# A change to a kernel

A Trainium2 kernel in Tile. Each change is traced through the code before it is run; then its result is given, and at the end why.

## The inputs

From the reference program:

~~~python
D_MODEL = 1024
BATCH = 1
SEQ = 1024
DEPTH = 2
HEAD_DIM = 64
GRID_W = 64
NA_HEADS = 4
SW_HEADS = 6
SW_KV_HEADS = 2
AX_HEADS = 6
AX_KV_HEADS = 2
MIX_WIDTH = (NA_HEADS + SW_HEADS + AX_HEADS) * HEAD_DIM
NA_WIN_ROWS = 8
NA_WIN_COLS = 16
SW_RADIUS = 128
BLOCK = 128
T5_BUCKETS = 32
T5_MAX_DIST = 128
ROPE_THETA = 10000.0
FFN_HIDDEN = ((8 * D_MODEL + 3 * 256 - 1) // (3 * 256)) * 256
IN_SPLITS = (NA_HEADS * HEAD_DIM, NA_HEADS * HEAD_DIM, NA_HEADS * HEAD_DIM,
             SW_HEADS * HEAD_DIM, SW_KV_HEADS * HEAD_DIM, SW_KV_HEADS * HEAD_DIM,
             AX_HEADS * HEAD_DIM, AX_KV_HEADS * HEAD_DIM, AX_KV_HEADS * HEAD_DIM)
IN_WIDTH = sum(IN_SPLITS)
GROUP_WIDTHS = (NA_HEADS * HEAD_DIM, SW_HEADS * HEAD_DIM, AX_HEADS * HEAD_DIM)
EPS = 1e-6
NEG_INF = -1e30
kernel_name = "hybrid_parallel_heads_encoder"
_drawn_inputs = setup_inputs
def setup_inputs(seed: int = 0) -> dict:
    key = jax.random.key(seed)
    ks = jax.random.split(key, 18)
    D = D_MODEL
    L = DEPTH
    F = FFN_HIDDEN
    def nrm(k, shape, scale):
        return jax.random.normal(k, shape, jnp.float32) * scale
    return {
        "x": nrm(ks[0], (BATCH, SEQ, D), 1.0),
        "c": nrm(ks[1], (BATCH, D), 1.0),
        "w_mod": nrm(ks[2], (L, D, 6 * D), 0.5 * D ** -0.5),
        "b_mod": nrm(ks[3], (L, 6 * D), 0.01),
        "g_attn": 1.0 + nrm(ks[4], (L, D), 0.01),
        "w_in": nrm(ks[5], (L, D, IN_WIDTH), D ** -0.5),
        "rpb_na": nrm(ks[6], (L, NA_HEADS, 2 * NA_WIN_ROWS - 1, 2 * NA_WIN_COLS - 1), 0.1),
        "sink_sw": nrm(ks[7], (L, SW_HEADS), 0.5),
        "t5_table": nrm(ks[8], (T5_BUCKETS, SW_HEADS), 0.1),
        "gq_ax": 1.0 + nrm(ks[9], (L, HEAD_DIM), 0.01),
        "gk_ax": 1.0 + nrm(ks[10], (L, HEAD_DIM), 0.01),
        "g_group": 1.0 + nrm(ks[11], (L, MIX_WIDTH), 0.01),
        "w_o": nrm(ks[12], (L, MIX_WIDTH, D), MIX_WIDTH ** -0.5),
        "g_ffn": 1.0 + nrm(ks[13], (L, D), 0.01),
        "w_gu": nrm(ks[14], (L, D, 2 * F), D ** -0.5),
        "w_down": nrm(ks[15], (L, F, D), F ** -0.5),
        "g_final": 1.0 + nrm(ks[16], (D,), 0.01),
    }
def setup_inputs(seed=0):
    import zlib
    import numpy as np
    out = dict(_drawn_inputs(seed))
    spreads = {}
    factors = {'g_attn': 8.0,
     'rpb_na': 6.647,
     'sink_sw': 8.0,
     't5_table': 7.348,
     'gq_ax': 8.0,
     'gk_ax': 8.0,
     'g_group': 8.0,
     'g_ffn': 8.0,
     'g_final': 5.791}
    for name, (base, spread) in spreads.items():
        noise = np.random.default_rng([zlib.crc32(name.encode()), seed]).standard_normal(out[name].shape)
        drawn = base * np.exp(spread * noise) if base else spread * noise
        out[name] = __import__('jax').numpy.asarray(drawn.astype(out[name].dtype))
    for name, factor in factors.items():
        out[name] = (out[name] * factor).astype(out[name].dtype)
    return out
~~~

## The kernel

This version passes the check below. Parts that the changes do not touch are left out, as marked.

~~~python
from contextlib import ExitStack
import numpy as np
import concourse.bass as bass
from concourse import mybir
from concourse._compat import with_exitstack
from concourse.masks import make_identity
F32 = mybir.dt.float32
F32R = mybir.dt.float32r
AF = mybir.ActivationFunctionType
ALU = mybir.AluOpType
AX = mybir.AxisListType
PSUM = bass.MemoryType.PSUM
DRAM = bass.MemoryType.DRAM
P = 128
D = 1024
S = 1024
KC = D // P
H = 512
FF = 2816
NF = FF // P
EPS = 1e-6
# ... lines 22 to 29 stand in the diff
    return ap.to_broadcast(shape)
# ... lines 31 to 37 stand in the diff
            kw["space"] = space
            if space == PSUM:
                kw.pop("side")
        cm = tc.tile_pool(**kw)
        p = cm.__enter__()
        return cm, p
    def close(cm):
        cm.__exit__(None, None, None)
    cp = ctx.enter_context(tc.tile_pool(name="const", bufs=1))
    wp = ctx.enter_context(tc.tile_pool(name="weights", bufs=1))
    dp = ctx.enter_context(tc.tile_pool(name="dram", bufs=1, space=DRAM))
    ident = cp.tile([P, P], F32, name="ident")
# ... lines 50 to 52 left out
    ones = cp.tile([P, 1], F32, name="ones")
    dve.memset(ones, 1.0)
    epst = cp.tile([P, 1], F32, name="epst")
    dve.memset(epst, EPS)
    condT = cp.tile([P, KC], F32, name="condT")
# ... lines 58 to 61 left out
    xd = dp.tile([P, KC, S], F32, name="xd")
    qkd = dp.tile([8, 2, 2, 64, S], F32, name="qkd")
    zAd = dp.tile([4, P, 23, 64], F32, name="zAd")
    skA = [dp.tile([64, 1860], F32, name=f"skA{l}") for l in range(2)]
    skB = dp.tile([6, P, 512], F32, name="skB")
    biasB = dp.tile([6, P, 384], F32, name="biasB")
    def stage():
        return wp.tile([P, 1024], F32, name="wst", tag="wst", bufs=2)
    def parts(t, a):
        return t if a == 1 else t.rearrange("p (a b) -> p a b", a=a)
    def split_tile(st, a=1, hl=None, eng=None):
        pl, tag, bufs = hl or (wp, "whl", 8)
        hi = pl.tile([P, 1024], F32R, name="whi", tag=tag, bufs=bufs)
        lo = pl.tile([P, 1024], F32R, name="wlo", tag=tag, bufs=bufs)
        act.copy(hi, st)
        (eng or pool).tensor_tensor(out=lo, in0=st, in1=f32(hi), op=ALU.subtract)
        return parts(hi, a), parts(lo, a)
    def split_w(src, a=1, hl=None, eng=None):
        st = stage()
        for dst, s in src(parts(st, a)):
            sp.dma_start(dst, s)
        return split_tile(st, a, hl, eng)
    def w_in_src(l, cols, kp):
        def src(v):
            rows = A["w_in"][l, 2 * kp * P : (2 * kp + 2) * P, :]
            rows = rows.rearrange("(k p) n -> p k n", p=P)
            o = 0
            for a, b in cols:
                yield v[:, :, o : o + b - a], rows[:, :, a:b]
                o += b - a
        return src
    C_COLS = [(1408, 1920)]
    V_COLS = [(512, 768), (1280, 1408), (1920, 2048)]
# ... lines 95 to 98 left out
    def w_rows(w, r0, hl=None):
        return split_w(lambda v: [(v, w[r0 : r0 + P, :])], 1, hl)
    def mm3(ps, ah, al, bh, bl, first, last):
        pe.matmul(ps, ah, bh, start=first, stop=False)
        pe.matmul(ps, al, bh, start=False, stop=False)
        pe.matmul(ps, ah, bl, start=False, stop=last)
    def mod_finish(l, g, ps, cols=slice(0, 8)):
# ... lines 106 to 117 left out
    def mod_step(l, g, k, acc, shared):
        st = (
            wp.tile([P, 1024], F32, name="wmt", tag="whl", bufs=8) if shared else stage()
        )
        sp.dma_start(st, A["w_mod"][l, k * P : (k + 1) * P, g * 1024 : (g + 1) * 1024])
        ck = condT[:, k : k + 1]
        if k == 0:
            dve.tensor_scalar(out=acc, in0=st, scalar1=ck, scalar2=None, op0=ALU.mult)
        else:
            dve.scalar_tensor_tensor(
                out=acc, in0=st, scalar=ck, in1=acc, op0=ALU.mult, op1=ALU.add
            )
    def mod_columns(l, g, acc, psp, tag="mm"):
        ps = psp.tile([P, 512], F32, name="ps_mod", tag=tag)
        for n in range(8):
            pe.matmul(
                ps[:, n : n + 1], acc[:, n * P : (n + 1) * P], ones, start=True, stop=True
            )
        mod_finish(l, g, ps[:, 0:8])
    def acc_tile():
# ... lines 138 to 156 stand in the diff
        for n in range(KC):
            if n == 0:
                act.activation(ssq, xt[:, n, c], AF.Square)
                continue
            sq = ntp.tile([P, H], F32, name="sq", tag="sq", bufs=2)
            act.activation(sq, xt[:, n, c], AF.Square)
            (eng or dve).tensor_tensor(out=ssq, in0=ssq, in1=sq, op=ALU.add)
        return ssq
    def rstd_cols(ssqs, width, nt, sp_, psp, tag="mm"):
        ps = psp.tile([P, 512], F32, name="ps_st", tag=tag)
        for j in range(nt):
            for i, s in enumerate(ssqs):
                pe.matmul(
                    ps[:, j : j + 1],
                    s[:, j * P : (j + 1) * P],
                    ones,
                    start=(i == 0),
                    stop=(i == len(ssqs) - 1),
                )
        r = sp_.tile([P, 8], F32, name="rstd", tag="rstd", bufs=2)
        act.activation(r[:, :nt], ps[:, :nt], AF.Sqrt, bias=epst, scale=1.0 / width)
        dve.reciprocal(r[:, :nt], r[:, :nt])
        return r
    def spread(r, j0, psp, tag="mm"):
        ps = psp.tile([P, 512], F32, name="ps_r", tag=tag)
        for j in range(4):
            pe.transpose(
                ps[:, j * P : (j + 1) * P], bc(r[:, j0 + j : j0 + j + 1], [P, P]), ident
            )
        return ps
    def h_chunk(ntp, rows, xt, half, n, l, o, sh0, hh, hl, on_pool):
        c = slice(half * H, (half + 1) * H)
        t = ntp.tile([P, H], F32, name="nt", tag="nt", bufs=3)
        sh = mods[l][:, sh0 + n : sh0 + n + 1]
        dve.scalar_tensor_tensor(
            out=t, in0=xt[:, n, c], scalar=gsc[l][:, o + n : o + n + 1], in1=rows,
            op0=ALU.mult, op1=ALU.mult,
        )
        act.activation(hh[:, n, c], t, AF.Identity, bias=sh)
        if on_pool:
            pool.tensor_scalar(
                out=t, in0=t, scalar1=1.0, scalar2=sh, op0=ALU.mult, op1=ALU.add
            )
            pool.tensor_tensor(out=hl[:, n, c], in0=t, in1=f32(hh[:, n, c]), op=ALU.subtract)
        else:
            dve.scalar_tensor_tensor(
                out=hl[:, n, c], in0=t, scalar=sh, in1=f32(hh[:, n, c]),
                op0=ALU.add, op1=ALU.subtract,
            )
    def norm_h(ntp, psp, xt, half, l, o, sh0, hh, hl):
        ssq = square_sum(ntp, xt, half)
        rows = spread(rstd_cols([ssq], D, 4, ntp, psp), 0, psp)
        for n in range(KC):
            h_chunk(ntp, rows, xt, half, n, l, o, sh0, hh, hl, n % 2)
    ps_cm, psl = open_pool("ps0", bufs=8, space=PSUM)
    x_cm, xp = open_pool("x", side="left")
    xt = xp.tile([P, KC, S], F32, name="xt")
    h_cm, hp = open_pool("h", side="right")
# ... lines 215 to 293 stand in the diff
            mm3(
# ... lines 295 to 306 stand in the diff
        sp.dma_start(
            skA[l], bc(A["rpb_na"][l].rearrange("h i d -> (h i d)")[None, :], [64, 1860])
        )
    close(st_cm)
    for l in range(2):
        last_layer = l == 1
# ... lines 313 to 341 stand in the diff
            ts_ = slice(t * P, (t + 1) * P)
            ps = psl.tile([P, 512], F32, name="ps_c", tag="mm")
            for k in range(KC):
# ... lines 345 to 361 stand in the diff
                out=q,
                in0=ps.rearrange("p (h d) -> p h d", h=8),
                in1=bc(r8[:, :, None], [P, 8, 64]),
# ... lines 365 to 372 stand in the diff
            q5 = q.rearrange("p h (a b f) -> p h a b f", a=2, b=2)
            t5_ = t2.rearrange("p h (a b f) -> p h a b f", a=2, b=2)
            s4 = cst[:, 1, :].rearrange("p (a b f) -> p a b f", a=2, b=2)
            for b in range(2):
                pool.tensor_tensor(
                    out=t5_[:, :, :, b, :],
                    in0=q5[:, :, :, 1 - b, :],
# ... lines 380 to 398 stand in the diff
            for g in range(2):
                pq = psl.tile([P, 4, P], F32R, name="pq", tag="mm")
                for i in range(4):
# ... lines 402 to 419 stand in the diff
            for k in range(KC):
                wh, wl = wV[k // 2]
                mm3(ps, hh[:, k, ts_], hl[:, k, ts_], wh[:, k % 2], wl[:, k % 2], k == 0, k == 7)
            return ps
        def v_split(t, ps):
            p3 = ps.rearrange("p (h d) -> p h d", h=8)
            act.copy(vs[:, t, :, 0:64], p3)
# ... lines 427 to 438 stand in the diff
            oneh = ct.tile([32, 512], F32R, name="oneh")
# ... lines 440 to 487 stand in the diff
                    z[hf * 64 : hf * 64 + 64],
                    bass.AP(
                        tensor=skA[l].tensor,
                        offset=skA[l].offset + 15 + h * 465 + 31 * (1 - hf),
                        ap=[[1859, 64], [31, 14], [1, 64]],
                    ),
                )
# ... lines 495 to 527 stand in the diff
        y_cm, yp = open_pool("y", side="right")
        y = yp.tile([P, 8, S], F32, name="y")
        at_cm, atp = open_pool("att", side="right")
        psS_cm, psS = open_pool("psS", bufs=2, space=PSUM)
        psT_cm, psT = open_pool("psT", bufs=PS_T, space=PSUM)
        psV_cm, psV = open_pool("psV", bufs=4 - PS_T, space=PSUM)
        edge = [
            atp.tile([P, 2, 2, 256], F32R, name="edge", tag="edge", bufs=2) for _ in range(2)
# ... lines 536 to 564 left out
        class Pair:
            def __init__(self, row, vh, p):
                self.row, self.vh, self.p = row, vh, p
                self.rs = rs_tile()
# ... lines 569 to 585 left out
            def combine(self):
                r0 = (self.row % 2) * 64
                o0 = 64 - r0
                half = self.p // 2
                t = atp.tile([P, H], F32, name="cmb", tag="cmb", bufs=1)
                act.copy(t[r0 : r0 + 64], self.pvt[o0 : o0 + 64])
                dve.tensor_tensor(
                    out=y[r0 : r0 + 64, self.row // 2, half * H : (half + 1) * H],
                    in0=self.pvt[r0 : r0 + 64],
                    in1=t[r0 : r0 + 64],
                    op=ALU.add,
                )
        open_pv = [None]
# ... lines 599 to 606 stand in the diff
                j = 2 * self.p + c
                s = psS.tile([P, 1024], F32, name="sC", tag="S")
                for kb in range(2):
                    ks = slice(kb * 512, (kb + 1) * 512)
# ... lines 611 to 624 left out
            def turn(self, c):
# ... lines 626 to 628 left out
                for kb in range(2):
                    T = t_tile()
                    for i in range(4):
                        kc = kb * 4 + i
                        pe.transpose(T[:, i, :], self.pr[c][:, kc * P : (kc + 1) * P], ident)
                    split_pt(T, self.pt[kb][0][:, :, cc], self.pt[kb][1][:, :, cc])
            def pv(self, part):
                self.products(
                    [
                        (kb * 4 + i, self.pt[kb][0][:, i, :], self.pt[kb][1][:, i, :])
                        for kb in range(2)
                        for i in range(4)
# ... lines 641 to 661 stand in the diff
            def __init__(self, h, p, head):
                super().__init__(h, h, p)
                self.hd = head
                self.inner = p in (1, 2)
                self.pr = [None, None]
            def qk(self, c):
                rs, z, j = self.rs, self.hd.z, 2 * self.p + c
                s = psS.tile([P, 2, 512], F32, name="sA", tag="S")
                pr = self.pr[c] = pr_tile()
                if self.inner:
                    k0 = P * (j - 2)
                    parts = [(s[:, 0, :288], k0, 288), (s[:, 1, :288], k0 + 288, 288)]
# ... lines 674 to 679 left out
                else:
                    parts = [(s[:, 0, :], 0 if self.p == 0 else 512, 512)]
# ... lines 682 to 695 left out
                act.activation(
                    pw, pw, AF.Exp, bias=rs[:, c : c + 1], scale=-1.0,
                    accum_out=rs[:, 2 + c : 3 + c],
# ... lines 699 to 701 left out
            def turn(self, c):
# ... lines 703 to 712 left out
                if c and self.inner:
# ... lines 714 to 716 left out
                    pe.transpose(T[:, 1, :], self.pr[1][:, 512:640], ident)
# ... lines 718 to 720 left out
            def pv(self, part):
                k0 = {0: 0, 1: 1, 2: 3, 3: 4}[self.p]
                movs = [(k0 + i, self.pt[0][:, i, :], self.pt[1][:, i, :]) for i in range(4)]
                if self.inner:
                    e = self.e
                    movs.append((k0 - 1, e[:, 0, 0, :], e[:, 1, 0, :]))
                    movs.append((k0 + 4, e[:, 0, 1, :], e[:, 1, 1, :]))
# ... lines 728 to 735 stand in the diff
                sp.dma_start(self.z, biasB[h])
        class PairB(Pair):
            def __init__(self, h, p, group, head):
                super().__init__(4 + h, 4 + h // 3, p)
                self.gr, self.hd, self.h = group, head, h
                self.left, self.right = p > 0, p < 3
            def qk(self, c):
# ... lines 743 to 764 left out
                act.activation(
                    pr[:, c, a : b + 1], pr[:, c, a : b + 1], AF.Exp, bias=rs[:, c : c + 1],
                    scale=-1.0, accum_out=rs[:, 2 + c : 3 + c],
# ... lines 768 to 807 left out
        def norm_sum(chunks, ss, last):
            n = chunks[last]
            for half in range(2):
# ... lines 811 to 814 left out
                sq = atp.tile([P, H], F32, name="gsq", tag="cmb", bufs=1)
                act.activation(sq, y[:, n, c], AF.Square)
                pool.tensor_tensor(out=ss[:, c], in0=ss[:, c], in1=sq, op=ALU.add)
        def norm_scale(chunks, r):
            for half in range(2):
                c = slice(half * H, (half + 1) * H)
                ps = spread(r, 4 * half, psT, tag="T")
                rb = atp.tile([P, H], F32, name="rb", tag="rb", bufs=2)
# ... lines 823 to 827 left out
        for h in range(6):
            for p in range(4):
                stream.append((lambda h=h, p=p: PairC(h, p), None))
        for h in range(4):
            for p in range(4):
                stream.append((lambda h=h, p=p: PairA(h, p, heads["A", h]), None))
        for h in range(6):
            for p in range(4):
                stream.append(
                    (lambda h=h, p=p: PairB(h, p, heads["G", h // 3], heads["B", h]), None)
                )
# ... lines 839 to 847 stand in the diff
        norms = {
            23: ((5, 6, 7), 384.0), 39: ((0, 1), 256.0), 63: ((2, 3, 4), 384.0),
# ... lines 850 to 888 left out
        ps_cm, psl = open_pool("ps1", bufs=8, space=PSUM)
        x_cm, xp = open_pool("x", side="left")
        xt = xp.tile([P, KC, S], F32, name="xt")
# ... lines 892 to 896 left out
        for half, pl in ((0, y0p), (1, y1p)):
            yhl.append([pl.tile([P, 8, H], F32R, name=f"yhl{half}{i}") for i in range(2)])
        korder = (5, 6, 7, 0, 1, 2, 3, 4)
        for half in range(2):
            c = slice(half * H, (half + 1) * H)
            for k in korder:
                g = vec[:, 64 + k : 65 + k]
                act.activation(yhl[half][0][:, k, :], y[:, k, c], AF.Copy, scale=g)
                dve.scalar_tensor_tensor(
                    out=yhl[half][1][:, k, :], in0=y[:, k, c], scalar=g,
                    in1=f32(yhl[half][0][:, k, :]), op0=ALU.mult, op1=ALU.subtract,
                )
        def residual(ps, n, c, g0):
            dve.scalar_tensor_tensor(
                out=xt[:, n, c], in0=ps, scalar=mod[:, g0 + n : g0 + n + 1], in1=xt[:, n, c],
                op0=ALU.mult, op1=ALU.add,
            )
        pss = [psl.tile([P, 512], F32, name="ps_o", tag="mm") for _ in range(8)]
# ... lines 915 to 921 stand in the diff
                    pss[n], wh[:, ns], wl[:, ns], yhl[0][0][:, k, :], yhl[0][1][:, k, :],
                    ki == 0, ki == 7,
# ... lines 924 to 929 stand in the diff
        hh = hp.tile([P, KC, S], F32R, name="hh2")
        hl = hp.tile([P, KC, S], F32R, name="hl2")
        nt_cm, ntp = open_pool("nt", side="right")
        for n in range(KC):
            wh, wl = w_cols(w_o, n * P)
            ps = psl.tile([P, 512], F32, name="ps_o", tag="mm")
            for ki, k in enumerate(korder):
                mm3(ps, wh[:, k], wl[:, k], yhl[1][0][:, k, :], yhl[1][1][:, k, :], ki == 0, ki == 7)
            residual(ps, n, slice(H, S), 16)
        for half in range(2):
# ... lines 940 to 956 left out
        def gu_block(b):
# ... lines 958 to 967 left out
            order = [(0, 0), (0, 1), (1, 0), (1, 1)]
            if b == 0:
                order = [(0, 0), (1, 0), (0, 1), (1, 1)]
# ... lines 971 to 973 left out
        def down(b, gs, ws, half):
            c = slice(half * H, (half + 1) * H)
            for n in range(KC):
                ns = slice(n * P, (n + 1) * P)
                ps = psl.tile([P, 512], F32, name="ps_d", tag="mm")
                for i in range(2):
                    mm3(
                        ps, ws[i][0][:, ns], ws[i][1][:, ns], gs[i][0][:, c], gs[i][1][:, c],
# ... lines 982 to 987 stand in the diff
            gs = gu_block(b)
            if prev is not None and b < NB - 1:
                ws = []
                for i in range(2):
                    ws.append(w_rows(w_down, (2 * prev[0] + i) * P, (ffp, "wd", 4)))
                    mod_next(psl)
                for half in range(2):
                    down(*prev, ws, half)
            elif prev is not None:
# ... lines 997 to 1003 left out
        for half in range(2):
# ... lines 1005 to 1007 left out
        if not last_layer:
            h_cm, hp = open_pool("h", side="right")
            hh = hp.tile([P, KC, S], F32R, name="hh")
            hl = hp.tile([P, KC, S], F32R, name="hl")
# ... lines 1012 to 1018 left out
    for half in range(2):
        ssq = square_sum(ntp, xt, half)
# ... lines 1021 to 1078 left out
def kernel(**inputs):
# ... lines 1080 to 1083 left out
    arrays, A, C = {}, {}, {}
# ... lines 1085 to 1087 left out
        A[name] = nc.dram_tensor(
            f"in_{name}_dram", a.shape, mybir.dt.from_np(a.dtype), kind="ExternalInput"
        ).ap()
    for name, a in _constants().items():
        arrays[f"const_{name}_dram"] = a
        C[name] = nc.dram_tensor(
# ... lines 1094 to 1100 left out
~~~

## The check

Each version is built for the chip and then run in the instruction-level simulator with its race detector on. The run must end, and the outputs must be finite and agree with the reference within bounds. A version can fail by a data race, a semaphore race, a deadlock, NaN or inf, wrong values, a read of memory that it has not written, or a refusal by the build. The simulator fills memory that was never written with NaN and refuses most reads of bytes that still belong to an earlier tile. Tile gives a tile its slot at its first write; tiles of one tag take their slots in the order in which the code first writes them, while other ready work may be reordered; a deadlock over slots is found when the kernel is built.

## Change 1, to the kernel above

~~~diff
--- before.py
+++ after.py
@@ -22,8 +22,27 @@
 MASKED = 1e30
 BIG = 3.0e38
 PS_T = 3
-class Ctx:
-    pass
+class Engine:
+    def __init__(self, tc, engine):
+        self.tc, self.engine = tc, engine
+        self.pinned, self.last = False, None
+    def __getattr__(self, name):
+        op = getattr(self.engine, name)
+        def issue(*args, **kwargs):
+            ins = op(*args, **kwargs)
+            if self.pinned:
+                if self.last is not None:
+                    self.tc.add_manual_dep(
+                        ins.ins,
+                        self.last,
+                        mybir.DependencyInfo(
+                            mybir.DependencyClass.NoSync, mybir.DependencyReason.DATA
+                        ),
+                        reason="order",
+                    )
+                self.last = ins.ins.name
+            return ins
+        return issue
 def f32(ap):
     return ap.bitcast(F32)
 def bc(ap, shape):
@@ -31,7 +50,12 @@
 @with_exitstack
 def trunk(ctx: ExitStack, tc, A, C, out, dbg=None):
     nc = tc.nc
-    pe, act, dve, pool, sp = nc.tensor, nc.scalar, nc.vector, nc.gpsimd, nc.sync
+    pe, act, dve, pool, sp = (
+        Engine(tc, e) for e in (nc.tensor, nc.scalar, nc.vector, nc.gpsimd, nc.sync)
+    )
+    def pin(engines, on):
+        for e in engines:
+            e.pinned = on
     def open_pool(name, bufs=1, side="left", space=None):
         kw = dict(name=name, bufs=bufs, side=side, reuse_waits="tile")
         if space is not None:
@@ -138,19 +162,19 @@
         return cp.tile([P, 1024], F32, name="acc", tag="acc")
     todo = [(0, g) for g in (2, 3, 4, 5)] + [(1, g) for g in range(6)]
     going = [0, None]
+    def mod_flush(psp):
+        if going[0] == KC:
+            mod_columns(*todo.pop(0), going[1], psp)
+            going[0] = 0
     def mod_next(psp, shared=False):
-        if not todo:
+        if psp is not None:
+            mod_flush(psp)
+        if not todo or going[0] == KC:
             return
-        l, g = todo[0]
-        k = going[0]
-        if k == 0:
+        if going[0] == 0:
             going[1] = cp.tile([P, 1024], F32, name="acc", tag="acc")
-        mod_step(l, g, k, going[1], shared)
+        mod_step(*todo[0], going[0], going[1], shared)
         going[0] += 1
-        if k == KC - 1:
-            mod_columns(l, g, going[1], psp)
-            todo.pop(0)
-            going[0] = 0
     def square_sum(ntp, xt, half, eng=None):
         ssq = ntp.tile([P, H], F32, name="ssq", tag="ssq", bufs=2)
         c = slice(half * H, (half + 1) * H)
@@ -215,79 +239,112 @@
     hh = hp.tile([P, KC, S], F32R, name="hh")
     hl = hp.tile([P, KC, S], F32R, name="hl")
     st_cm, stp = open_pool("start", side="right")
-    c8 = stp.tile([KC, P], F32, name="c8")
-    sp.dma_start(c8, A["c"][0].rearrange("(k p) -> k p", p=P))
-    act.activation(c8, c8, AF.Silu)
-    pst = psl.tile([P, 512], F32, name="pst", tag="mm")
-    pe.transpose(pst[:, :KC], c8, ident[:KC, :KC])
-    dve.tensor_copy(condT, pst[:, :KC])
-    for l in range(2):
+    s2_cm, stp2 = open_pool("start2", side="left")
+    def x_load(half):
+        xn = []
+        for j in range(4):
+            t = stp.tile([P, D], F32, name="xn", tag="xn", bufs=4)
+            r0 = half * H + j * P
+            sp.dma_start(t, A["x"][0, r0 : r0 + P, :])
+            xn.append(t)
+        return xn
+    def x_rms(half, xn):
+        r = stp2.tile([P, 4], F32, name="rx", tag="rx", bufs=2)
+        for j in range(4):
+            junk = stp.tile([P, D], F32, name="junk", tag="junk", bufs=1)
+            act.activation(junk, xn[j], AF.Square, accum_out=r[:, j : j + 1])
+        act.activation(r, r, AF.Sqrt, bias=epst, scale=1.0 / D)
+        dve.reciprocal(r, r)
+        ps = spread(r, 0, psl)
+        rb = stp2.tile([P, H], F32, name="rb", tag="rb", bufs=2)
+        act.copy(rb, ps)
+        return rb
+    def x_turn(half, xn, ns):
+        c = slice(half * H, (half + 1) * H)
+        for n in ns:
+            ps = psl.tile([P, 512], F32, name="ps_x", tag="mm")
+            for i in range(4):
+                pe.transpose(
+                    ps[:, i * P : (i + 1) * P], xn[i][:, n * P : (n + 1) * P], ident
+                )
+            if n % 2:
+                act.copy(xt[:, n, c], ps)
+            else:
+                dve.tensor_copy(xt[:, n, c], ps)
+    def load_vecs(l):
         v = stp.tile([72, P], F32, name="v72", tag="v72", bufs=2)
-        sp.dma_start(v[0:48], A["b_mod"][l].rearrange("(k p) -> k p", p=P))
-        sp.dma_start(v[48:56], A["g_attn"][l].rearrange("(k p) -> k p", p=P))
-        sp.dma_start(v[56:64], A["g_ffn"][l].rearrange("(k p) -> k p", p=P))
-        sp.dma_start(v[64:72], A["g_group"][l].rearrange("(k p) -> k p", p=P))
+        pool.dma_start(v[0:48], A["b_mod"][l].rearrange("(k p) -> k p", p=P))
+        pool.dma_start(v[48:56], A["g_attn"][l].rearrange("(k p) -> k p", p=P))
+        pool.dma_start(v[56:64], A["g_ffn"][l].rearrange("(k p) -> k p", p=P))
+        pool.dma_start(v[64:72], A["g_group"][l].rearrange("(k p) -> k p", p=P))
+        return v
+    def turn_vecs(l, v):
         pst = psl.tile([P, 512], F32, name="pst", tag="mm")
         pe.transpose(pst[:, :72], v, ident[:72, :72])
         dve.tensor_copy(vecs[l], pst[:, :72])
-    def x_load(half):
-        xn = []
-        for j in range(2):
-            t = stp.tile([P, 2, D], F32, name="xn", tag="xn", bufs=3)
-            r0 = half * H + j * 2 * P
-            sp.dma_start(t, A["x"][0, r0 : r0 + 2 * P, :].rearrange("(i p) d -> p i d", p=P))
-            xn.append(t)
-        return xn
-    def x_turn(half, xn):
-        for n in range(KC):
-            ps = psl.tile([P, 512], F32, name="ps_x", tag="mm")
-            for i in range(4):
-                pe.transpose(
-                    ps[:, i * P : (i + 1) * P], xn[i // 2][:, i % 2, n * P : (n + 1) * P], ident
-                )
-            if n % 2 and half == 0:
-                dve.tensor_copy(xt[:, n, half * H : (half + 1) * H], ps)
-            else:
-                act.copy(xt[:, n, half * H : (half + 1) * H], ps)
-        return square_sum(stp, xt, half, pool if half else dve)
-    def x_rows(ssq):
-        ps = spread(rstd_cols([ssq], D, 4, stp, psl), 0, psl)
-        rb = stp.tile([P, H], F32, name="rb", tag="rb", bufs=2)
-        act.copy(rb, ps)
-        return rb
-    rows = [x_rows(x_turn(0, x_load(0))), None]
-    T0 = 4
-    pssC = [psl.tile([P, 512], F32, name="ps_c", tag="mm") for _ in range(T0)]
-    wC = []
-    for n in range(KC):
-        gm = stp.tile([P, KC, 2, P], F32, name="gm", tag="gm", bufs=2)
+    def gm_load(n):
+        gm = stp.tile([P, KC, 2, P], F32, name="gm", tag="gm", bufs=3)
         for g in range(2):
             c0 = g * 1024 + n * P
             sp.dma_start(
                 gm[:, :, g, :], A["w_mod"][0, :, c0 : c0 + P].rearrange("(k p) n -> p k n", p=P)
             )
-        if n % 2 == 0:
-            wC.append(split_w(w_in_src(0, C_COLS, n // 2), 2))
-        if n == 3:
-            xn1 = x_load(1)
+        return gm
+    def gemv_block(n, gm):
         ga = stp.tile([P, 2 * P], F32, name="ga", tag="ga", bufs=2)
+        gb = stp.tile([P, 3, 2 * P], F32, name="gb", tag="gb", bufs=1)
         for k in range(KC):
             src = gm[:, k, :, :].rearrange("p g n -> p (g n)")
             ck = condT[:, k : k + 1]
             if k == 0:
                 dve.tensor_scalar(out=ga, in0=src, scalar1=ck, scalar2=None, op0=ALU.mult)
-            else:
+            elif k < 5:
                 dve.scalar_tensor_tensor(
                     out=ga, in0=src, scalar=ck, in1=ga, op0=ALU.mult, op1=ALU.add
                 )
+            else:
+                act.activation(gb[:, k - 5, :], src, AF.Copy, scale=ck)
+                if k > 5:
+                    pool.tensor_tensor(
+                        out=gb[:, 0, :], in0=gb[:, 0, :], in1=gb[:, k - 5, :], op=ALU.add
+                    )
         ps = psl.tile([P, 512], F32, name="ps_mod", tag="mm")
         for g in range(2):
-            pe.matmul(
-                ps[:, g : g + 1], ga[:, g * P : (g + 1) * P], ones, start=True, stop=True
-            )
+            for i, t in enumerate((ga, gb[:, 0, :])):
+                pe.matmul(
+                    ps[:, g : g + 1], t[:, g * P : (g + 1) * P], ones,
+                    start=(i == 0), stop=(i == 1),
+                )
         for g in range(2):
             mod_finish(0, g, ps[:, g : g + 1], slice(n, n + 1))
-        h_chunk(stp, rows[0], xt, 0, n, 0, 0, 0, hh, hl, True)
+    c8 = stp.tile([KC, P], F32, name="c8")
+    sp.dma_start(c8, A["c"][0].rearrange("(k p) -> k p", p=P))
+    xn0 = x_load(0)
+    v0 = load_vecs(0)
+    act.activation(c8, c8, AF.Silu)
+    gms = {0: gm_load(0)}
+    wC = [split_w(w_in_src(0, C_COLS, 0), 2)]
+    gms[1] = gm_load(1)
+    pst = psl.tile([P, 512], F32, name="pst", tag="mm")
+    pe.transpose(pst[:, :KC], c8, ident[:KC, :KC])
+    dve.tensor_copy(condT, pst[:, :KC])
+    x_turn(0, xn0, range(KC))
+    rows = [x_rms(0, xn0), None]
+    turn_vecs(0, v0)
+    gms[2] = gm_load(2)
+    gemv_block(0, gms.pop(0))
+    T0 = 4
+    pssC = [psl.tile([P, 512], F32, name="ps_c", tag="mm") for _ in range(T0)]
+    for n in range(KC):
+        if n % 2 == 0 and n < 6:
+            wC.append(split_w(w_in_src(0, C_COLS, n // 2 + 1), 2))
+        if n + 3 < KC:
+            gms[n + 3] = gm_load(n + 3)
+        if n == 4:
+            xn1 = x_load(1)
+        if n + 1 < KC:
+            gemv_block(n + 1, gms.pop(n + 1))
+        h_chunk(stp2, rows[0], xt, 0, n, 0, 0, 0, hh, hl, n % 2)
         wh, wl = wC[n // 2]
         for t in range(T0):
             ts_ = slice(t * P, (t + 1) * P)
@@ -295,12 +352,19 @@
                 pssC[t], hh[:, n, ts_], hl[:, n, ts_], wh[:, n % 2], wl[:, n % 2],
                 n == 0, n == KC - 1,
             )
+        if n == 4:
+            v1 = load_vecs(1)
         if n == 5:
-            ssq1 = x_turn(1, xn1)
-        if n == 7:
-            rows[1] = x_rows(ssq1)
+            x_turn(1, xn1, range(0, 4))
+        if n == 6:
+            x_turn(1, xn1, range(4, KC))
+            turn_vecs(1, v1)
+            rows[1] = x_rms(1, xn1)
     for n in range(KC):
-        h_chunk(stp, rows[1], xt, 1, n, 0, 0, 0, hh, hl, n % 2)
+        sp.dma_start(xd[:, n, 0:H], xt[:, n, 0:H])
+    for n in range(KC):
+        h_chunk(stp2, rows[1], xt, 1, n, 0, 0, 0, hh, hl, n % 2)
+    close(s2_cm)
     sp.dma_start(sinkc, bc(A["sink_sw"].rearrange("l h -> (l h)")[None, :], [P, 12]))
     dve.tensor_scalar(out=sinkc, in0=sinkc, scalar1=-1.0, scalar2=None, op0=ALU.mult)
     for l in range(2):
@@ -313,29 +377,24 @@
         w_in, w_o, w_gu, w_down = A["w_in"][l], A["w_o"][l], A["w_gu"][l], A["w_down"][l]
         mod, vec = mods[l], vecs[l]
         for n in range(KC):
-            sp.dma_start(xd[:, n, :], xt[:, n, :])
+            if l:
+                sp.dma_start(xd[:, n, :], xt[:, n, :])
+            else:
+                sp.dma_start(xd[:, n, H:S], xt[:, n, H:S])
         close(x_cm)
         qk_cm, qkp = open_pool("qk", side="left")
         ct_cm, ct = open_pool("ct", side="left")
         def qk_tile():
-            return qkp.tile([P, S], F32R, name="qk", tag="qk", bufs=10)
-        qkC = [[qk_tile() for _ in range(5)] for _ in range(2)]
+            return qkp.tile([P, 5, S], F32R, name="qk", tag="qk", bufs=2)
+        qkC = [qk_tile() for _ in range(2)]
+        sx = [ct.tile([P, 1024], F32, name="sx", tag="sx", bufs=4) for _ in range(4)]
         g8 = ct.tile([P, 8, 64], F32, name="g8")
         sp.dma_start(g8[:, 0:6, :], bc(A["gq_ax"][l][None, None, :], [P, 6, 64]))
         sp.dma_start(g8[:, 6:8, :], bc(A["gk_ax"][l][None, None, :], [P, 2, 64]))
-        pool.tensor_scalar(
-            out=g8[:, 0:6, :], in0=g8[:, 0:6, :], scalar1=0.125, scalar2=1.0,
-            op0=ALU.mult, op1=ALU.mult,
-        )
+        act.activation(g8[:, 0:6, :], g8[:, 0:6, :], AF.Copy, scale=0.125)
         if l:
             pssC = []
             wC = [split_w(w_in_src(l, C_COLS, kp), 2) for kp in range(4)]
-        sx = []
-        for kp in range(4):
-            st = ct.tile([P, 1024], F32, name="sx", tag="sx", bufs=4)
-            for dst, v in w_in_src(l, V_COLS, kp)(parts(st, 2)):
-                sp.dma_start(dst, v)
-            sx.append(st)
         def c_proj(t):
             if t < len(pssC):
                 return pssC[t]
@@ -345,17 +404,18 @@
                 wh, wl = wC[k // 2]
                 mm3(ps, hh[:, k, ts_], hl[:, k, ts_], wh[:, k % 2], wl[:, k % 2], k == 0, k == 7)
             return ps
-        def c_rope(t, ps):
+        def c_norm(t, ps):
             ts_ = slice(t * P, (t + 1) * P)
             cst = ct.tile([P, 2, 64], F32, name="cst", tag="cst", bufs=2)
             sp.dma_start(cst, C["rope"][ts_])
-            sq = ct.tile([P, 512], F32, name="csq", tag="t1", bufs=6)
+            sq = ct.tile([P, 512], F32, name="csq", tag="t1", bufs=5)
             act.activation(sq, ps, AF.Square)
             r8 = ct.tile([P, 8], F32, name="r8", tag="r8", bufs=2)
             dve.tensor_reduce(
                 out=r8, in_=sq.rearrange("p (h d) -> p h d", h=8), axis=AX.X, op=ALU.add
             )
             act.activation(r8, r8, AF.Sqrt, bias=epst, scale=1.0 / 64)
+            yield
             dve.reciprocal(r8, r8)
             q = ct.tile([P, 8, 64], F32, name="cq", tag="cq", bufs=2)
             dve.tensor_tensor(
@@ -365,8 +425,8 @@
                 op=ALU.mult,
             )
             dve.tensor_tensor(out=q, in0=q, in1=g8, op=ALU.mult)
-            t1 = ct.tile([P, 8, 64], F32, name="ct1", tag="t1", bufs=6)
-            t2 = ct.tile([P, 8, 64], F32, name="ct2", tag="t1", bufs=6)
+            t1 = ct.tile([P, 8, 64], F32, name="ct1", tag="t1", bufs=5)
+            t2 = ct.tile([P, 8, 64], F32, name="ct2", tag="t1", bufs=5)
             pool.tensor_tensor(
                 out=t1, in0=q, in1=bc(cst[:, 0:1, :], [P, 8, 64]), op=ALU.mult
             )
@@ -380,19 +440,19 @@
                     in1=bc(s4[:, None, :, b, :], [P, 8, 2, 16]),
                     op=ALU.mult,
                 )
-            dve.tensor_tensor(out=t1, in0=t1, in1=t2, op=ALU.add)
+            yield t1, t2
+        def c_split(t1):
             qn = ct.tile([P, 2, 5, 2, 64], F32R, name="qn", tag="qn", bufs=3)
-            for g in range(2):
-                tq = t1[:, 3 * g : 3 * g + 3, :]
-                tk = bc(t1[:, 6 + g : 7 + g, :], [P, 2, 64])
-                act.copy(qn[:, g, 0:3, 0, :], tq)
-                dve.tensor_tensor(
-                    out=qn[:, g, 0:3, 1, :], in0=tq, in1=f32(qn[:, g, 0:3, 0, :]), op=ALU.subtract
-                )
-                act.copy(qn[:, g, 3, :, :], tk)
-                dve.tensor_tensor(
-                    out=qn[:, g, 4, :, :], in0=tk, in1=f32(qn[:, g, 3, :, :]), op=ALU.subtract
-                )
+            tq = t1[:, 0:6, :].rearrange("p (g h) d -> p g h d", g=2)
+            tk = bc(t1[:, 6:8, None, :], [P, 2, 2, 64])
+            act.copy(qn[:, :, 0:3, 0, :], tq)
+            act.copy(qn[:, :, 3, :, :], tk)
+            dve.tensor_tensor(
+                out=qn[:, :, 0:3, 1, :], in0=tq, in1=f32(qn[:, :, 0:3, 0, :]), op=ALU.subtract
+            )
+            dve.tensor_tensor(
+                out=qn[:, :, 4, :, :], in0=tk, in1=f32(qn[:, :, 3, :, :]), op=ALU.subtract
+            )
             return qn
         def c_turn(t, qn):
             ts_ = slice(t * P, (t + 1) * P)
@@ -402,18 +462,17 @@
                     pe.transpose(
                         pq[:, i, :], qn[:, g, i, :, :].rearrange("p a d -> p (a d)"), identr
                     )
-                for i in range(4):
-                    if i % 2:
-                        act.copy(qkC[g][i][:, ts_], f32(pq[:, i, :]))
-                    else:
-                        dve.tensor_copy(qkC[g][i][:, ts_], f32(pq[:, i, :]))
+                if g:
+                    act.copy(qkC[g][:, 0:4, ts_], f32(pq))
+                else:
+                    dve.tensor_copy(qkC[g][:, 0:4, ts_], f32(pq))
             pk = psl.tile([P, 2, P], F32R, name="pk", tag="mm")
             for g in range(2):
                 pe.transpose(
                     pk[:, g, :], qn[:, g, 4, :, :].rearrange("p a d -> p (a d)"), identr
                 )
-            act.copy(qkC[0][4][:, ts_], f32(pk[:, 0, :]))
-            dve.tensor_copy(qkC[1][4][:, ts_], f32(pk[:, 1, :]))
+            act.copy(qkC[0][:, 4, ts_], f32(pk[:, 0, :]))
+            dve.tensor_copy(qkC[1][:, 4, ts_], f32(pk[:, 1, :]))
         def v_proj(t):
             ts_ = slice(t * P, (t + 1) * P)
             ps = psl.tile([P, 512], F32, name="ps_v", tag="mm")
@@ -427,12 +486,9 @@
             dve.tensor_tensor(
                 out=vs[:, t, :, 64:128], in0=p3, in1=f32(vs[:, t, :, 0:64]), op=ALU.subtract
             )
-        qns = {}
-        for t in range(8):
-            ps = c_proj(t)
-            if t > 1:
-                c_turn(t - 2, qns.pop(t - 2))
-            qns[t] = c_rope(t, ps)
+        for kp in range(4):
+            for dst, v in w_in_src(l, V_COLS, kp)(parts(sx[kp], 2)):
+                sp.dma_start(dst, v)
         if l == 0:
             t5 = ct.tile([32, 6], F32, name="t5")
             sp.dma_start(t5, A["t5_table"])
@@ -440,48 +496,73 @@
             pool.dma_start(oneh, C["onehot"])
             mB = ct.tile([P, 384], F32, name="mB")
             sp.dma_start(mB, C["maskB"])
-            for h in range(6):
-                t5b = ct.tile([32, P], F32, name="t5b", tag="t5b", bufs=2)
-                t5h = ct.tile([32, 2, P], F32R, name="t5h", tag="t5h", bufs=2)
-                pool.tensor_copy(t5b, bc(t5[:, h : h + 1], [32, P]))
-                pool.tensor_copy(t5h[:, 0, :], t5b)
-                pool.tensor_tensor(
-                    out=t5h[:, 1, :], in0=t5b, in1=f32(t5h[:, 0, :]), op=ALU.subtract
-                )
-                ps = psl.tile([P, 512], F32, name="ps_b", tag="mm")
-                for i in range(2):
-                    pe.matmul(ps, t5h[:, i, :], oneh, start=(i == 0), stop=(i == 1))
-                u = ct.tile([P, 512], F32, name="u", tag="t1", bufs=6)
-                act.copy(u, ps)
-                sp.dma_start(skB[h], u)
-                b = ct.tile([P, 384], F32, name="bB", tag="t1", bufs=6)
-                sp.dma_start(
-                    b,
-                    bass.AP(
-                        tensor=skB.tensor, offset=skB[h].offset + 127, ap=[[511, P], [1, 384]]
-                    ),
-                )
-                pool.tensor_tensor(out=b, in0=mB, in1=b, op=ALU.subtract)
-                sp.dma_start(biasB[h], b)
-        wV = [split_tile(sx[kp], 2, eng=(dve if kp % 2 else pool)) for kp in range(4)]
+            t5h = ct.tile([32, 2, 6], F32R, name="t5h")
+            dve.tensor_copy(t5h[:, 0, :], t5)
+            dve.tensor_tensor(out=t5h[:, 1, :], in0=t5, in1=f32(t5h[:, 0, :]), op=ALU.subtract)
+        def bias_row(h):
+            ps = psl.tile([P, 512], F32, name="ps_b", tag="mm")
+            for i in range(2):
+                pe.matmul(
+                    ps, bc(t5h[:, i, h : h + 1], [32, P]), oneh, start=(i == 0), stop=(i == 1)
+                )
+            u = ct.tile([P, 512], F32, name="u", tag="bB", bufs=2)
+            act.copy(u, ps)
+            sp.dma_start(skB[h], u)
+        def bias_table(h):
+            b = ct.tile([P, 384], F32, name="bB", tag="bB", bufs=2)
+            sp.dma_start(
+                b,
+                bass.AP(
+                    tensor=skB.tensor, offset=skB[h].offset + 127, ap=[[511, P], [1, 384]]
+                ),
+            )
+            pool.tensor_tensor(out=b, in0=mB, in1=b, op=ALU.subtract)
+            sp.dma_start(biasB[h], b)
+        def split_wV():
+            return [split_tile(sx[kp], 2, eng=(dve if kp % 2 else pool)) for kp in range(4)]
+        ahead = 6 if l == 0 else 0
+        psc = {t: c_proj(t) for t in range(ahead)}
+        qts, qns = {}, {}
+        early = []
+        pin((dve, act, pool), True)
+        for t in range(9):
+            if t + ahead < 8:
+                psc[t + ahead] = c_proj(t + ahead)
+            if t < 8:
+                norm = c_norm(t, psc.pop(t))
+                next(norm)
+            if l == 0 and 3 <= t <= 6:
+                early.append(v_proj(t - 3))
+            if t < 8:
+                qts[t] = next(norm)
+            if t > 0:
+                t1, t2 = qts.pop(t - 1)
+                dve.tensor_tensor(out=t1, in0=t1, in1=t2, op=ALU.add)
+                qns[t - 1] = c_split(t1)
+            if t > 1:
+                c_turn(t - 2, qns.pop(t - 2))
+            if t + ahead == 7:
+                wV = split_wV()
+            if l == 0:
+                if 1 <= t <= 6:
+                    bias_row(t - 1)
+                if 2 <= t <= 7:
+                    bias_table(t - 2)
+        pin((dve, act, pool), False)
+        while len(early) < 2:
+            early.append(v_proj(len(early)))
+        c_turn(7, qns.pop(7))
+        if l == 0:
+            early.append(v_proj(4))
+        close(ct_cm)
+        vs_cm, vsp = open_pool("vs", side="left")
+        vs = vsp.tile([P, 8, 8, P], F32R, name="vs")
         for t in range(8):
-            if t < 2:
-                c_turn(6 + t, qns.pop(6 + t))
-            if t == 2:
-                close(ct_cm)
-                vs_cm, vsp = open_pool("vs", side="left")
-                vs = vsp.tile([P, 8, 8, P], F32R, name="vs")
-                for i, ps in enumerate(early):
-                    v_split(i, ps)
-            ps = v_proj(t)
-            if t < 2:
-                early = [ps] if t == 0 else early + [ps]
-            else:
-                v_split(t, ps)
+            v_split(t, early[t] if t < len(early) else v_proj(t))
         ab_cm, ab = open_pool("ab", side="left")
         mA = ab.tile([P, 64], F32, name="mA")
         sp.dma_start(mA, C["maskA"])
-        for h in range(4):
+        def z_load(h):
             z = ab.tile([P, 14, 64], F32, name="zt", tag="zt", bufs=2)
             for hf in range(2):
                 sp.dma_start(
@@ -495,33 +576,44 @@
             pool.tensor_tensor(
                 out=z, in0=bc(mA[:, None, :], [P, 14, 64]), in1=z, op=ALU.subtract
             )
+            return z
+        def z_store(h, z):
             sp.dma_start(zAd[h, :, 0:14, :], z)
             pool.memset(z[64:128, 2, :], MASKED)
             pool.memset(z[0:64, 10, :], MASKED)
+            return z
+        def z_inner(h, z):
             sp.dma_start(zAd[h, :, 14:23, :], z[:, 2:11, :])
         for oc in range(8):
             c0 = oc * P if oc < 4 else 768 + (oc - 4) * P
             isq = oc in (0, 1, 4, 5, 6)
             wh, wl = w_cols(w_in, c0)
+            if oc < 4:
+                z = z_load(oc)
+            if 1 <= oc < 5:
+                z_inner(oc - 1, zp)
             for half in range(2):
+                if oc < 4 and half:
+                    zp = z_store(oc, z)
                 c = slice(half * H, (half + 1) * H)
                 ps = psl.tile([P, 512], F32, name="ps_ab", tag="mm")
                 for k in range(KC):
                     mm3(ps, wh[:, k], wl[:, k], hh[:, k, c], hl[:, k, c], k == 0, k == 7)
-                o = ab.tile([P, 2, H], F32, name="qko", tag="qko", bufs=2)
-                ob = ab.tile([P, H], F32R, name="qkh", tag="qkh", bufs=2)
-                act.activation(o[:, 0, :], ps, AF.Copy, scale=-0.125 if isq else 1.0)
-                act.activation(ob, ps, AF.Copy, scale=-0.125 if isq else 1.0)
-                dve.tensor_tensor(
-                    out=o[:, 1, :], in0=o[:, 0, :], in1=f32(ob), op=ALU.subtract
+                o = ab.tile([P, 2, H], F32R, name="qko", tag="qko", bufs=2)
+                sc = -0.125 if isq else 1.0
+                act.activation(o[:, 0, :], ps, AF.Copy, scale=sc)
+                dve.scalar_tensor_tensor(
+                    out=o[:, 1, :], in0=ps, scalar=sc, in1=f32(o[:, 0, :]),
+                    op0=ALU.mult, op1=ALU.subtract,
                 )
                 if l == 0:
                     mod_next(psl, shared=True)
                 for j in range(2):
                     sp.dma_start(
                         qkd[oc, j, :, :, c].rearrange("z p t -> p z t"),
-                        o[j * 64 : j * 64 + 64],
+                        f32(o[j * 64 : j * 64 + 64]),
                     )
+        mod_flush(psl)
         close(ab_cm)
         close(h_cm)
         close(ps_cm)
@@ -599,8 +691,9 @@
         class PairC(Pair):
             def __init__(self, h, p):
                 super().__init__(10 + h, 6 + h // 3, p)
-                self.q = qkC[h // 3][h % 3]
-                self.k = qkC[h // 3][3:]
+                g = qkC[h // 3]
+                self.q = g[:, h % 3, :]
+                self.k = [g[:, 3, :], g[:, 4, :]]
                 self.pr = [None, None]
             def qk(self, c):
                 rs = self.rs
@@ -641,21 +734,18 @@
                     ],
                     part,
                 )
-        def load_q(oc, j):
-            dst = qk_tile()
-            pool.dma_start(dst, qkd[oc, j].rearrange("z p t -> (z p) t"))
+        def load_q(dst, oc, j):
+            sp.dma_start(f32(dst), qkd[oc, j].rearrange("z p t -> (z p) t"))
             return dst
-        def load_k(oc, j):
-            res = []
+        def load_k(t, oc, j):
             for z in range(2):
-                dst = qk_tile()
-                pool.dma_start(dst, bc(qkd[oc, j, z : z + 1], [2, 64, S]))
-                res.append(dst)
-            return res
+                sp.dma_start(f32(t[:, z, :]), bc(qkd[oc, j, z : z + 1], [2, 64, S]))
+            return [t[:, 0, :], t[:, 1, :]]
         class HeadA:
             def __init__(self, h):
-                self.k = load_k(2 + h // 2, h % 2)
-                self.q = load_q(h // 2, h % 2)
+                t = qk_tile()
+                self.k = load_k(t, 2 + h // 2, h % 2)
+                self.q = load_q(t[:, 2, :], h // 2, h % 2)
                 self.z = atp.tile([P, 23, 64], F32, name="zA", tag="zA", bufs=2)
                 sp.dma_start(self.z, zAd[h])
         class PairA(Pair):
@@ -728,8 +818,12 @@
                 self.products(movs, part)
         class GroupB:
             def __init__(self, g):
-                self.k = load_k(7, g)
-                self.q = [load_q(4 + h // 2, h % 2) for h in range(3 * g, 3 * g + 3)]
+                t = qk_tile()
+                self.k = load_k(t, 7, g)
+                self.q = [
+                    load_q(t[:, 2 + h % 3, :], 4 + h // 2, h % 2)
+                    for h in range(3 * g, 3 * g + 3)
+                ]
         class HeadB:
             def __init__(self, h):
                 self.z = atp.tile([P, 384], F32, name="bz", tag="bz", bufs=2)
@@ -839,9 +933,9 @@
         preload = {}
         def at(n, key, make):
             preload.setdefault(n, []).append((key, make))
-        for n, h in ((14, 0), (18, 1), (25, 2), (29, 3)):
+        for n, h in ((14, 0), (25, 1), (29, 2), (33, 3)):
             at(n, ("A", h), lambda h=h: HeadA(h))
-        for n, g in ((36, 0), (42, 1)):
+        for n, g in ((37, 0), (41, 1)):
             at(n, ("G", g), lambda g=g: GroupB(g))
         for h in range(6):
             at(40 + 4 * h - 4, ("B", h), lambda h=h: HeadB(h))
@@ -915,7 +1009,7 @@
         for ki, k in enumerate(korder):
             wh, wl = w_rows(w_o, k * P)
             if l == 0:
-                mod_next(psl, shared=True)
+                mod_next(None, shared=True)
             for n in range(KC):
                 ns = slice(n * P, (n + 1) * P)
                 mm3(
@@ -924,6 +1018,7 @@
                 )
         for n in range(KC):
             residual(pss[n], n, slice(0, H), 16)
+        mod_flush(psl)
         close(y0_cm)
         close(y_cm)
         h_cm, hp = open_pool("h2", side="right")
@@ -982,6 +1077,7 @@
                         i == 0, i == 1,
                     )
                 residual(ps, n, c, 40)
+            mod_flush(psl)
         NB = NF // 2
         prev = None
         for b in range(NB):
~~~

### Trace

1. The hunks, in order.
 - `Ctx` becomes an `Engine` wrapper that adds NoSync edges while pinned.
 - `mod_next` is split, with a new `mod_flush`.
 - Start phase: new pool `start2`, `x_rms` on untransposed rows, `gm` bufs 3, `gb`, vector loads on the pool queue, and a one-block-ahead gemv.
 - `xd` is stored in halves. `qk` becomes [P,5,S] with 2 bufs. The `sx` loads move later.
 - `c_rope` becomes the generator `c_norm` plus `c_split`; tag `t1` goes from 6 to 5. `c_turn` copies are merged.
 - Bias building is split into row and table on tag `bB` (2). The loop over `t` is rewritten with `ahead`, and `wV` and early `v_proj` move inside it.
 - `z` work is interleaved with projections. `qko` becomes F32R.
 - `load_q`/`load_k` use sp with f32 views, and preload points move.
 - Flushes are added around `w_o` and in `down`.

2. Wrapper. `ins = op(...)`, then an edge from `ins.ins` to the previous instruction's name on that engine. Each edge points backwards in code order and joins instructions of one engine. `self.last` survives `pin(..., False)`, so layer 1's first pinned instruction points at layer 0's last one, again backwards. A cycle would need a slot whose release comes later in code order; the slot counts below decide this.

3. Start phase tiles. `gm` has 3 slots: blocks 0, 1 and 2 load before `gemv_block(0)`. At n=0 block 3 takes block 0's slot, whose readers are already written; at n=4 block 7 takes block 4's slot. `xn` has 4: `xn0` is last read by `x_rms(0)`, and `x_load(1)` comes at n=4. For `whl`, `wC[0..3]` takes exactly 8. `start` holds about 16+4+1+24+2+3+0.5 KiB and `start2` about 10 KiB, against about 61.5 KiB before, so there is no growth. `start2` sits above `x` on the left and closes first.

4. Are the new rstd rows laid out as the columns of `xt`? `xn[j]` holds token half·512+j·128+p, and `accum_out=r[:, j : j + 1]` sums its 1024 squares. `spread(r, 0, psl)` puts r[p,j] at column j·128+p. `x_turn` writes xn[i] at i·128+p. These match.

5. `gemv_block`: k=0..4 go to `ga`, k=5,6,7 to `gb[:,0..2]`, and pool adds 1 and 2 into 0. Each `ps[:, g]` gets start on `ga`, stop on `gb[:,0]`. The Trainium skill's PSUM page says a first matmul clears the bits of its whole bank. Group g=0 is closed before g=1 starts, so its sum survives. `gb` and `condT` are in SBUF, legal for pool. `turn_vecs(0, v0)` precedes the first `mod_finish`.

6. PSUM tag `mm`, 8 slots. Layer 0 holds `psc` 0..5, t=0 adds 6, giving seven. `c_norm(0)` frees one. At t=1 projection 7 makes seven again, norm 1 frees one, and `bias_row(0)` uses one. At t=2 five stay live plus two `pq` and one `pk`: eight. At t=3 the count is four projections, one early and three turns: eight. At t=5 it is 6, 7, three early and three: eight. After t=6, four early remain; the tail adds turns and a fifth early. In layer 1 `ahead` is 0, so the counts are smaller. The limit is met but not exceeded.

7. SBUF tags in the pinned loop. `t1`: at trip t, the previous t1 and t2, the new sq, t1 and t2 make five, exactly the bufs, and `c_split(t-1)` frees two before the next sq. `qn` 3: at most two are live. `bB` 2: u(0); u(1), b(0); ... ; b(5) at t=7; each is freed by its own DMA, independent of later code.

8. Does `split_wV` wait on something behind it? It needs all eight `whl` slots of `wC`. The last reader is `c_proj(7)`, written at t=1 in layer 0 before `t + ahead == 7` and at t=7 in layer 1. That needs only `hh`, `hl` and a slot from step 6. `sx` is filled before the loop. Layer 0's `v_proj(0)` comes at t=3, after `wV`. `early` then covers 0..4, and layer 1 fills 0 and 1. Every `v_split` index 0..7 has a source.

9. `c_split`: "(g h)" with g=2 gives heads 3g..3g+2, and k comes from 6+g. `qn[:, :, 0:3, 1]` gets the low parts, [3] the high k twice, [4] the low k twice. `c_turn` writes `0:4` and 4; `PairC` reads `h % 3`, 3 and 4. All five planes are written.

10. Slots of `qk`, 2. Group 0 is last read by pair 11, group 1 by pair 23. HeadA(0) loads at 14, HeadA(1) at 25, HeadA(2) at 29 after pairs 24..27, HeadA(3) at 33 after 28..31. G0 comes at 37 after 32..35, G1 at 41 after 36..39. Each is loaded before first use at 24, 28, 32, 36, 40 and 52. HeadA reads planes 0..2, all loaded; GroupB fills all five.

11. `sp.dma_start(f32(dst), ...)`: the Trainium skill's DMA page says a float32r destination always casts and a cast needs GpSimd; the f32 view on both sides is a plain copy, legal on sp. The values in `qkd` come from an F32R `o`, so they are already rounded, and the low half is ps·sc minus the stored high half. Whether the build wants an F32R-typed producer for these matmuls, the Trainium skill does not say.

12. `z`: 2 bufs. z(oc) loads, z_inner(oc-1) reads the old one, then z(oc) is stored and masked at half 1; oc=4 finishes z(3). The memsets follow the first store in code, so the tracked write-after-read orders them.
 `xd`: columns 0..511 are stored in the start, 512..1023 in layer 0's prologue. Nothing writes `xt` between.

13. Modulation groups. The 16 calls in the projection loop finish (0,2) at call 9's flush and (0,3) at `mod_flush(psl)`. The eight `mod_next(None)` calls sum (0,4) while `pss` owns all eight banks; its flush follows the residuals and precedes the FFN norm. `acc` is not overwritten, since no further call comes before that flush. (0,5) must be flushed before `residual(..., 40)` in the first `down`. The printed calls before it number two, so the rest are in left-out lines. The split newly puts the flush after that `residual` only if its eighth step is the very last call before `down`. Not decided by printed lines.

14. Broadcast `t5h[:, i, h : h + 1]` to [32,P] is a stationary operand with step 0, all 32 partitions written by dve; `oneh` is loaded before the pin.

15. Weighing. No printed access lacks a writer or an order, and no tag exceeds its slots. The riskiest new access is the pinned loop's eight-bank peak, closed by `psc.pop(t)` being consumed before `c_turn`. Residual doubts are the f32 view loads and the hidden count for (0,5). The forecast is a pass.

Verdict before the run: it passes the check (chance of passing: 77 in 100).

### Result

The version passed the check.

## Why change 1 passed

A near version deadlocked:

~~~text
DeadlockException: Deadlock detected!
Tile ps_mod_6051 (needed by I-6052, InstMatmult from kernel.py::31) is waiting for a slot of tag 'mm' of pool 'ps1' (bufs=8); all of that tag's slots are held by ps_o_5802, ps_o_5803, ps_o_5804, ps_o_5805, ps_o_5806, ps_o_5807, ps_o_5808, ps_o_5809.
If the tiles on a line above must be live at the same time, raise bufs= for their tag or give some of them another tag.
  line 1172, in kernel: with _tile.TileContext(nc) as tc:
~~~

From that version to this one (the hunks that bear on the fault; 6 others are left out):

~~~diff
--- before.py
+++ after.py
@@ -23,11 +23,24 @@
 BIG = 3.0e38
 PS_T = 3
-class InOrder:
+class Engine:
     def __init__(self, tc, engine):
         self.tc, self.engine = tc, engine
+        self.pinned, self.last = False, None
     def __getattr__(self, name):
         op = getattr(self.engine, name)
         def issue(*args, **kwargs):
-            return self.tc.keep_in_program_order(op(*args, **kwargs))
+            ins = op(*args, **kwargs)
+            if self.pinned:
+                if self.last is not None:
+                    self.tc.add_manual_dep(
+                        ins.ins,
+                        self.last,
+                        mybir.DependencyInfo(
+                            mybir.DependencyClass.NoSync, mybir.DependencyReason.DATA
+                        ),
+                        reason="order",
+                    )
+                self.last = ins.ins.name
+            return ins
         return issue
 def f32(ap):
@@ -39,6 +52,9 @@
     nc = tc.nc
     pe, act, dve, pool, sp = (
-        InOrder(tc, e) for e in (nc.tensor, nc.scalar, nc.vector, nc.gpsimd, nc.sync)
+        Engine(tc, e) for e in (nc.tensor, nc.scalar, nc.vector, nc.gpsimd, nc.sync)
     )
+    def pin(engines, on):
+        for e in engines:
+            e.pinned = on
     def open_pool(name, bufs=1, side="left", space=None):
         kw = dict(name=name, bufs=bufs, side=side, reuse_waits="tile")
@@ -147,17 +163,17 @@
     todo = [(0, g) for g in (2, 3, 4, 5)] + [(1, g) for g in range(6)]
     going = [0, None]
+    def mod_flush(psp):
+        if going[0] == KC:
+            mod_columns(*todo.pop(0), going[1], psp)
+            going[0] = 0
     def mod_next(psp, shared=False):
-        if not todo:
+        if psp is not None:
+            mod_flush(psp)
+        if not todo or going[0] == KC:
             return
-        l, g = todo[0]
-        k = going[0]
-        if k == 0:
+        if going[0] == 0:
             going[1] = cp.tile([P, 1024], F32, name="acc", tag="acc")
-        mod_step(l, g, k, going[1], shared)
+        mod_step(*todo[0], going[0], going[1], shared)
         going[0] += 1
-        if k == KC - 1:
-            mod_columns(l, g, going[1], psp)
-            todo.pop(0)
-            going[0] = 0
     def square_sum(ntp, xt, half, eng=None):
         ssq = ntp.tile([P, H], F32, name="ssq", tag="ssq", bufs=2)
@@ -991,5 +1010,5 @@
             wh, wl = w_rows(w_o, k * P)
             if l == 0:
-                mod_next(psl, shared=True)
+                mod_next(None, shared=True)
             for n in range(KC):
                 ns = slice(n * P, (n + 1) * P)
@@ -1000,4 +1019,5 @@
         for n in range(KC):
             residual(pss[n], n, slice(0, H), 16)
+        mod_flush(psl)
         close(y0_cm)
         close(y_cm)
~~~

The easiest place to break was the first `w_o` loop of layer 0. `pss` is eight `ps_o` tiles in tag `mm` of pool `ps1` (bufs=8), and each is freed only by its `residual`, after the `ki == 7` matmuls.

In the near version the eighth `mod_next(psl, shared=True)` reaches `mod_columns`, whose `ps_mod` matmul is written before the `ki == 7` matmuls. `InOrder` kept every engine in program order, `pe` included. I-6052 therefore waited for a slot while the matmuls that would free one stood behind it. The message names exactly this: `ps_mod_6051` waits, and eight `ps_o` tiles hold the tag.

Here `mod_next(None, shared=True)` skips `mod_flush`, and no further call comes before the flush to overwrite the finished sum. `mod_flush(psl)` comes after the eight residuals. `pe` is also never pinned.

The kernel before the change had the same early `mod_columns`. It had no forced order, so the last `w_o` matmuls could likely be scheduled ahead of it. The rule is from the message and the stated check: a tile needs a slot at its first write. Whether either edit alone would suffice is not run.

The trace in hindsight. The forecast was right. Step 13 decided it: it saw that the `mod_next(None)` calls run while `pss` owns all eight banks, and that the flush follows the residuals. Its count holds: 16 calls in the projection loop, then eight in `w_o`.



Step 15 ranks the pinned loop's eight-slot peak as riskiest; the near run shows the `w_o` loop to be the place that broke. Step 6's peak of eight leaves out the `bias_row` tile from t=2 on and counts the three turn tiles as held together; as written, each is copied out before the next, and the peak is seven.

Step 13 left open whether (0,5) is flushed before the first `residual(ps, n, c, 40)`, since the other calls are in left-out lines. Step 11 left open the f32 view loads. The pass settles both for the checker, not for the chip.

To carry over. When a change forces program order on an engine or moves a slot-taking matmul, find each place where one tag's tiles hold every slot. On an engine kept in program order, check that no new tile of that tag is first written before the instructions that their release needs.
